# Two-layer transformer trunk: differential attention, grouped-query attention, token-mixing unit and gated feed-forward

A Trainium2 kernel in Tile, and a series of changes to it. Each change is traced through the code, then its result is given.

The kernel keeps 512 tokens of width 1024 in `X`, with a transposed high/low float32r copy in `XT`, and runs two layers of four input projections, a token-mixing branch, two attention branches, an output projection and a gated feed-forward. Weight panels, apart from `out` panels 0 to 3, which `load_out_ac` puts into `XT`, are loaded in the fixed sequence `order`: `prefetch` takes two slots of `free` per panel, and `done` gives them back after the last matmul that reads the panel. TensorE sums into eight PSUM banks `B[0]` to `B[7]`, ScalarE and VectorE evacuate them, and GPSIMD does some SBUF-only arithmetic. Large SBUF tiles share tags such as `r0`, `va` and `we` with one buffer each, so a tag's next tile gets its slot only when every access of the previous tile has finished. The framework derives all waits from the order in which the code reads and writes each tile.

## The inputs

The reference program's inputs, by name, type and shape:

~~~text
x: float32 [1, 512, 1024]
w_in: float32 [2, 1024, 2048]
w_out: float32 [2, 1024, 1024]
lam_qk: float32 [2, 4, 32]
a_subln_g: float32 [2, 64]
b_q_norm_g: float32 [2, 64]
b_k_norm_g: float32 [2, 64]
c_ln_g: float32 [2, 256]
c_ln_b: float32 [2, 256]
c_w_s: float32 [2, 4, 128, 128]
c_b_s: float32 [2, 4, 128]
ln1_g: float32 [2, 1024]
ln1_b: float32 [2, 1024]
w_gate: float32 [2, 1024, 2816]
w_up: float32 [2, 1024, 2816]
w_down: float32 [2, 2816, 1024]
ln2_g: float32 [2, 1024]
ln2_b: float32 [2, 1024]
~~~

## The kernel

This version passes the check below.

~~~python
import math
import os
import numpy as np
import concourse.bacc as bacc
import concourse.bass as bass
import concourse.tile as tile
from concourse import mybir
from concourse.bass_utils import run_bass_kernel_spmd
from concourse.masks import make_identity
F32 = mybir.dt.float32
F32R = mybir.dt.float32r
AF = mybir.ActivationFunctionType
ALU = mybir.AluOpType
AX = mybir.AxisListType
PSUM = bass.MemoryType.PSUM
P = 128
D = 1024
T = 512
NT = T // P
DEPTH = 2
FFN = 2816
NF = FFN // P
KD = D // P
EPS = 1e-5
ALPHA = (2 * DEPTH) ** 0.25
NTAIL = 3
def r(ap):
    return ap.bitcast(F32R)
class Trunk:
    def __init__(self, nc, tc, dram, pool, psum):
        self.nc, self.tc, self.d, self.pool = nc, tc, dram, pool
        sb = lambda name, n: pool.tile([P, n], F32, name=name)
        self.X = sb("X", NT * D).rearrange("p (t d) -> p t d", t=NT)
        self.XT = sb("XT", 2 * KD * T)
        self.xT = [self.XT[:, i * KD * T:(i + 1) * KD * T].rearrange("p (k t) -> p k t", k=KD) for i in range(2)]
        self.GB = sb("GB", 2 * D)
        self.nring, self.nraw = 8, 2
        RING = sb("RING", self.nring * 1024)
        self.ring = [RING[:, i * 1024:(i + 1) * 1024] for i in range(self.nring)]
        RAW = sb("RAW", self.nraw * 1024)
        self.raw = [RAW[:, i * 1024:(i + 1) * 1024] for i in range(self.nraw)]
        self.rawi = 0
        self.ident = sb("ident", P)
        self.identr = sb("identr", P)
        self.tabs = sb("tabs", 4 * NT * 64)
        self.st = st = sb("st", 480)
        self.banks = [psum.tile([P, T], F32, name=f"bank{i}") for i in range(8)]
        make_identity(nc, self.ident)
        nc.vector.tensor_copy(out=r(self.identr), in_=self.ident)
        self.mhalf = st[:, 0:8]
        nc.vector.memset(self.mhalf, -0.5)
        tab = self.tabs.rearrange("p (a t d) -> p a t d", a=4, t=NT)
        self.cosA, self.sinA, self.cosB, self.sinB = (tab[:, i] for i in range(4))
    def region(self, tag, name, n):
        return self.pool.tile([P, n], F32, tag=tag, name=name)
    def start_layer(self, l):
        self.mixAC = self.region("r0", f"mixAC{l}", 4096).rearrange("p (h k t) -> p h k t", h=2, k=4)
        rope = self.region("r1a", f"rope{l}", 2048).rearrange("p (i t) -> p i t", i=4)
        self.t1, self.t2, self.sq = [rope[:, 0], rope[:, 1]], rope[:, 2], rope[:, 3]
        self.nat = self.region("r1b", f"nat{l}", 2048)
        self.qkA = [self.region(f"qk{i}", f"qkA{i}{l}", 4096).rearrange("p (a m t) -> p a m t", a=2, m=4) for i in range(2)]
        self.kT = self.region("kT", f"kT{l}", 2048).rearrange("p (a t) -> p a t", a=4)
        va = self.region("va", f"va{l}", 2048)
        self.V = va[:, 0:1536].rearrange("p (t d) -> p t d", t=NT)
        self.oT = va[:, 1536:2048]
        we = self.region("we", f"we{l}", 6144)
        self.E = we[:, 4096:6144]
        self.tk = [self.E[:, 256 * i:256 * (i + 1)].rearrange("p (t d) -> p t d", t=NT) for i in range(2)]
        ht = lambda off, n: we[:, off:off + n]
        self.Wall = ht(0, 4096)
        self.W = [ht(2048 * i, 2048).rearrange("p (k q) -> p k q", k=NT) for i in range(2)]
        self.uv = ht(0, 2048).rearrange("p (t d) -> p t d", t=NT)
        self.vn = ht(2048, 1024).rearrange("p (t d) -> p t d", t=NT)
        self.co = ht(3072, 1024).rearrange("p (t d) -> p t d", t=NT)
    def start_q_b(self, l):
        self.qTB = self.region("qk0", f"qTB{l}", 4096).rearrange("p (h t) -> p h t", h=8)
    def start_mix_b(self, l):
        self.mixB = [self.region(t, f"mixB{t}{l}", 2048).rearrange("p (k t) -> p k t", k=4) for t in ("r1a", "r1b")]
    def start_ffn(self, l):
        slots = []
        for tag, n in (("r0", 4096), ("r1a", 2048), ("r1b", 2048), ("qk0", 4096), ("qk1", 4096), ("kT", 2048), ("we", 6144)):
            t = self.region(tag, f"ffn{tag}{l}", n)
            slots += [t[:, i * 1024:(i + 1) * 1024] for i in range(n // 1024)]
        self.hT, self.extra = slots[:NF], slots[NF:]
        self.SG = self.region("va", f"sg{l}", 2048)
    def mix(self, kk):
        if kk < 4:
            return [self.mixAC[:, i, kk] for i in range(2)]
        return [self.mixB[i][:, kk - 4] for i in range(2)]
    def mm(self, out, lhs, rhs, start, stop):
        nc = self.nc
        lh, ll = r(lhs[0]), r(lhs[1])
        rh, rl = r(rhs[0]), r(rhs[1])
        nc.tensor.matmul(out, lh, rh, start=start, stop=False)
        nc.tensor.matmul(out, lh, rl, start=False, stop=False)
        nc.tensor.matmul(out, ll, rh, start=False, stop=stop)
    def put(self, dst, src):
        nc = self.nc
        nc.scalar.copy(out=r(dst[0]), in_=src)
        nc.vector.tensor_tensor(out=r(dst[1]), in0=src, in1=dst[0], op=ALU.subtract)
    def load(self, src, slots, raw=None):
        nc = self.nc
        hi, lo = slots
        if raw is None:
            raw = self.raw[self.rawi % self.nraw]
            self.rawi += 1
        nc.sync.dma_start(out=raw, in_=src)
        self.put([hi, lo], raw)
        return [hi, lo]
def build(nc, tc, d, ctx_pools):
    pool, psum = ctx_pools
    k = Trunk(nc, tc, d, pool, psum)
    NS = 2
    X, xT, B, st, ident = k.X, k.xT, k.banks, k.st, k.ident
    ACT, DVE, POOL, PE, SYNC = nc.scalar, nc.vector, nc.gpsimd, nc.tensor, nc.sync
    stp = [8]
    def small(n):
        if stp[0] + n > st.shape[1]:
            stp[0] = 8
        a = st[:, stp[0]:stp[0] + n]
        stp[0] += n
        return a
    def rsqrt(out, src, n):
        POOL.tensor_tensor(out=out, in0=src, in1=k.mhalf[:, 0:n], op=ALU.pow)
    order = []
    for l in range(DEPTH):
        for p in range(4):
            for i in range(4):
                order.append(("in", l, p, i))
        for i in (4, 5, 6, 7):
            order.append(("out", l, i))
        for j in range(NF):
            order.append(("gu", l, j, 0))
            order.append(("gu", l, j, 1))
        for j in range(NF):
            order.append(("dn", l, j))
    src = {}
    for key in order + [("out", l, i) for l in range(DEPTH) for i in range(4)]:
        if key[0] == "in":
            src[key] = d["w_in"][key[1], key[2], key[3]]
        elif key[0] == "out":
            src[key] = d["w_out"][key[1], key[2]]
        elif key[0] == "gu":
            src[key] = d["w_gu"][key[1], key[2], key[3]]
        else:
            src[key] = d["w_dn"][key[1], key[2]]
    free = list(k.ring)
    held = {}
    nxt = [0]
    def prefetch():
        while nxt[0] < len(order) and len(free) >= NS:
            key = order[nxt[0]]
            nxt[0] += 1
            s = [free.pop(0) for _ in range(NS)]
            held[key] = (k.load(src[key], s), s)
    def need(key):
        if key not in held:
            prefetch()
        return held[key][0]
    def done(key):
        free.extend(held.pop(key)[1])
        prefetch()
    def load_out_ac(l):
        xs = [k.XT[:, i * 1024:(i + 1) * 1024] for i in range(4 * NS)]
        for i in range(4):
            held[("out", l, i)] = (k.load(src[("out", l, i)], xs[NS * i:NS * i + NS]), [])
    def residual(tb, banks, scale):
        for n in range(2):
            xs = X[:, tb, n * T:(n + 1) * T]
            if scale is None:
                DVE.tensor_tensor(out=xs, in0=xs, in1=banks[n], op=ALU.add)
            else:
                DVE.scalar_tensor_tensor(out=xs, in0=xs, scalar=scale, in1=banks[n], op0=ALU.mult, op1=ALU.add)
    def layer_norm(tb):
        bs = small(12).rearrange("p (a c) -> p a c", a=2)
        for n in range(2):
            DVE.bn_stats(out=bs[:, n], in_=X[:, tb, n * T:(n + 1) * T])
        mv = small(2)
        DVE.bn_aggr(out=mv, in_=bs)
        ve = small(1)
        DVE.tensor_scalar_add(out=ve, in0=mv[:, 1:2], scalar1=EPS)
        rs = small(1)
        rsqrt(rs, ve, 1)
        xs = X[:, tb]
        DVE.scalar_tensor_tensor(out=xs, in0=xs, scalar=mv[:, 0:1], in1=k.GB[:, 0:D], op0=ALU.subtract, op1=ALU.mult)
        DVE.scalar_tensor_tensor(out=xs, in0=xs, scalar=rs, in1=k.GB[:, D:2 * D], op0=ALU.mult, op1=ALU.add)
    def transpose_x(tb, banks):
        for hf in range(2):
            for c in range(4):
                kk = hf * 4 + c
                PE.transpose(banks[hf][:, c * P:(c + 1) * P], X[:, tb, kk * P:(kk + 1) * P], ident)
            k.put([x[:, hf * 4:hf * 4 + 4, tb * P:(tb + 1) * P] for x in xT],
                  banks[hf].rearrange("p (c t) -> p c t", c=4))
    def load_gb(l, which):
        SYNC.dma_start(out=k.GB[:, 0:D], in_=d[f"ln{which}_g"][l:l + 1, :].broadcast_to([P, D]))
        SYNC.dma_start(out=k.GB[:, D:2 * D], in_=d[f"ln{which}_b"][l:l + 1, :].broadcast_to([P, D]))
    k.start_layer(0)
    raws = k.raw + [k.E[:, 0:1024], k.E[:, 1024:2048]]
    for c in range(KD):
        raw = k.Wall[:, c * T:(c + 1) * T]
        SYNC.dma_start(out=raw, in_=d["xT"][c])
        k.put([x[:, c] for x in xT], raw)
        if c % 2 == 0:
            i = c // 2
            key = ("in", 0, 0, i)
            s = [free.pop(0) for _ in range(NS)]
            held[key] = (k.load(src[key], s, raws[i]), s)
            nxt[0] += 1
    SYNC.dma_start(out=k.tabs, in_=d["tabs"])
    prefetch()
    for tb in range(NT):
        SYNC.dma_start(out=X[:, tb], in_=d["x"][tb * P:(tb + 1) * P, :])
    for l in range(DEPTH):
        if l > 0:
            k.start_layer(l)
        lam_init = 0.8 - 0.6 * math.exp(-0.3 * l)
        G = k.GB
        wsT = G[:, 0:512].rearrange("p (g q) -> p g q", g=4)
        clg, clb = G[:, 512:768], G[:, 768:1024]
        gq, gk, gsub = G[:, 1024:1088], G[:, 1088:1152], G[:, 1152:1216]
        lamq = G[:, 1216:1344]
        bs_ = G[:, 1344:1348]
        rt = G[:, 1408:1408 + 128].rearrange("p (a d) -> p a d", a=2)
        SYNC.dma_start(out=wsT, in_=d["c_w_sT"][l])
        SYNC.dma_start(out=clg, in_=d["c_ln_g"][l:l + 1, :].broadcast_to([P, 256]))
        SYNC.dma_start(out=clb, in_=d["c_ln_b"][l:l + 1, :].broadcast_to([P, 256]))
        SYNC.dma_start(out=gq, in_=d["b_q_norm_g"][l:l + 1, :].broadcast_to([P, 64]))
        SYNC.dma_start(out=gk, in_=d["b_k_norm_g"][l:l + 1, :].broadcast_to([P, 64]))
        SYNC.dma_start(out=gsub, in_=d["a_subln_g"][l:l + 1, :].broadcast_to([P, 64]))
        SYNC.dma_start(out=lamq, in_=d["lam_qk"][l:l + 1, :].broadcast_to([P, 128]))
        SYNC.dma_start(out=bs_, in_=d["c_b_sT"][l])
        def in_proj(p, banks, outer_tb, evac):
            keys = [("in", l, p, i) for i in range(4)]
            def w(kk):
                return [a[:, (kk % 2) * T:(kk % 2 + 1) * T] for a in need(keys[kk // 2])]
            def x_(kk, tb):
                return [a[:, kk, tb * P:(tb + 1) * P] for a in xT]
            if outer_tb:
                for tb in range(NT):
                    bk = B[banks[tb % len(banks)]]
                    for kk in range(KD):
                        k.mm(bk, x_(kk, tb), w(kk), kk == 0, kk == KD - 1)
                        if tb == NT - 1 and kk % 2 == 1:
                            done(keys[kk // 2])
                    evac(tb, bk)
            else:
                for kk in range(KD):
                    for tb in range(NT):
                        k.mm(B[banks[tb]], x_(kk, tb), w(kk), kk == 0, kk == KD - 1)
                    if kk % 2 == 1:
                        done(keys[kk // 2])
                for tb in range(NT):
                    evac(tb, B[banks[tb]])
        def evac_c(tb, bk):
            uv = k.uv[:, tb]
            ACT.activation(out=uv, in_=bk, func=AF.Gelu_apprx_tanh)
            v = uv[:, 256:512]
            bs = small(6)
            DVE.bn_stats(out=bs, in_=v)
            mv = small(2)
            DVE.bn_aggr(out=mv, in_=bs)
            ve = small(1)
            DVE.tensor_scalar_add(out=ve, in0=mv[:, 1:2], scalar1=EPS)
            rs = small(1)
            rsqrt(rs, ve, 1)
            DVE.scalar_tensor_tensor(out=v, in0=v, scalar=mv[:, 0:1], in1=clg, op0=ALU.subtract, op1=ALU.mult)
            DVE.scalar_tensor_tensor(out=k.vn[:, tb], in0=v, scalar=rs, in1=clb, op0=ALU.mult, op1=ALU.add)
        in_proj(0, [0, 1, 2, 5], l > 0, evac_c)
        pr = small(64)
        lq4 = lamq.rearrange("p (a b c) -> p a b c", a=2, b=2)
        DVE.tensor_tensor(out=pr.rearrange("p (a c) -> p a c", a=2), in0=lq4[:, :, 0], in1=lq4[:, :, 1], op=ALU.mult)
        sm = small(2)
        DVE.tensor_reduce(out=sm, in_=pr.rearrange("p (a c) -> p a c", a=2), op=ALU.add, axis=AX.X)
        tri = [0]
        def rbank():
            b = B[(3, 4, 5, 6, 7)[tri[0] % 5]]
            tri[0] += 1
            return b
        evi = [0]
        def move(out, src):
            evi[0] += 1
            if evi[0] % 2:
                ACT.copy(out=out, in_=src)
            else:
                DVE.tensor_copy(out=out, in_=src)
        def split(hi, lo, src):
            ACT.copy(out=r(hi), in_=src)
            DVE.tensor_tensor(out=r(lo), in0=src, in1=hi, op=ALU.subtract)
        def turn(out, src):
            PE.matmul(out, r(src), r(k.identr), start=True, stop=True)
        def evac_a(tb, bk):
            t1, t2 = k.t1[tb % 2], k.t2
            v4 = lambda t: t.rearrange("p (a m c) -> p a m c", a=2, m=8)
            v5 = lambda t: t.rearrange("p (a m h c) -> p a m h c", a=2, m=8, h=2)
            ca = k.cosA[:, tb].rearrange("p (a c) -> p a c", a=2).unsqueeze(2).broadcast_to([P, 2, 8, 32])
            sa = k.sinA[:, tb].rearrange("p (a h c) -> p a h c", a=2, h=2)
            DVE.tensor_tensor(out=v4(t1), in0=v4(bk), in1=ca, op=ALU.mult)
            for h in range(2):
                s_ = sa[:, :, h].unsqueeze(2).broadcast_to([P, 2, 8, 16])
                DVE.tensor_tensor(out=v5(t2)[:, :, :, h], in0=v5(bk)[:, :, :, 1 - h], in1=s_, op=ALU.mult)
            POOL.tensor_tensor(out=t1, in0=t1, in1=t2, op=ALU.add)
            nq = k.nat[:, 0:1024].rearrange("p (m e s c) -> p m e s c", m=8, e=2, s=2)
            nk = k.nat[:, 1024:2048].rearrange("p (m s e c) -> p m s e c", m=8, s=2, e=2)
            for a, hi, lo in ((0, nq[:, :, :, 0], nq[:, :, :, 1]), (1, nk[:, :, 0], nk[:, :, 1])):
                split(hi, lo, v4(t1)[:, a].unsqueeze(2).broadcast_to([P, 8, 2, 32]))
            for a in range(2):
                for i in range(2):
                    tbk = rbank()
                    for c in range(4):
                        o = (8 * a + 4 * i + c) * P
                        turn(tbk[:, c * P:(c + 1) * P], k.nat[:, o:o + P])
                    move(r(k.qkA[i][:, a, :, tb * P:(tb + 1) * P]), tbk.rearrange("p (c t) -> p c t", c=4))
        in_proj(1, [0, 1], True, evac_a)
        for g2 in range(2):
            mb = B[2]
            for gg in range(2):
                g = g2 * 2 + gg
                PE.matmul(mb[:, gg * 256:(gg + 1) * 256].rearrange("p (n d) -> p n d", n=NT),
                          wsT[:, g], k.vn[:, :, g * 64:(g + 1) * 64], start=True, stop=True)
                DVE.scalar_tensor_tensor(
                    out=k.co[:, :, g * 64:(g + 1) * 64],
                    in0=mb[:, gg * 256:(gg + 1) * 256].rearrange("p (n d) -> p n d", n=NT),
                    scalar=bs_[:, g:g + 1], in1=k.uv[:, :, g * 64:(g + 1) * 64], op0=ALU.add, op1=ALU.mult)
            tbk = rbank()
            for tb in range(NT):
                PE.transpose(tbk[:, tb * P:(tb + 1) * P], k.co[:, tb, g2 * P:(g2 + 1) * P], ident)
            k.put(k.mix(2 + g2), tbk)
        def rope_b(tb, src, nh, t1, t2, sq, cosg, sing):
            n = nh * 64
            t1, t2, sq = t1[:, 0:n], t2[:, 0:n], sq[:, 0:n]
            hd = lambda t: t.rearrange("p (h d) -> p h d", h=nh)
            ax = lambda t: t.rearrange("p (h a e c) -> p h a e c", h=nh, a=2, e=2)
            ACT.activation(out=sq, in_=src, func=AF.Square)
            ms = small(nh)
            DVE.tensor_reduce(out=ms, in_=hd(sq), op=ALU.add, axis=AX.X)
            me = small(nh)
            DVE.tensor_scalar(out=me, in0=ms, scalar1=1.0 / 64, scalar2=EPS, op0=ALU.mult, op1=ALU.add)
            rs = small(nh)
            rsqrt(rs, me, nh)
            DVE.tensor_tensor(out=hd(t1), in0=hd(src), in1=cosg.unsqueeze(1).broadcast_to([P, nh, 64]), op=ALU.mult)
            sg = sing.rearrange("p (a e c) -> p a e c", a=2, e=2)
            for e in range(2):
                DVE.tensor_tensor(out=ax(t2)[:, :, :, e], in0=ax(src)[:, :, :, 1 - e],
                                  in1=sg[:, :, e].unsqueeze(1).broadcast_to([P, nh, 2, 16]), op=ALU.mult)
            POOL.tensor_tensor(out=t1, in0=t1, in1=t2, op=ALU.add)
            DVE.tensor_tensor(out=hd(t1), in0=hd(t1), in1=rs.unsqueeze(2).broadcast_to([P, nh, 64]), op=ALU.mult)
            return t1
        def gain_tabs(g, scale, dst_c, dst_s):
            gv = g.rearrange("p (a e c) -> p a e c", a=2, e=2)
            rg = rt[:, 0]
            rv = rg.rearrange("p (a e c) -> p a e c", a=2, e=2)
            for e in range(2):
                POOL.tensor_scalar_mul(out=rv[:, :, e], in0=gv[:, :, 1 - e], scalar1=scale)
            gs = rt[:, 1]
            POOL.tensor_scalar_mul(out=gs, in0=g, scalar1=scale)
            POOL.tensor_tensor(out=dst_c, in0=k.cosB, in1=gs.unsqueeze(1).broadcast_to([P, NT, 64]), op=ALU.mult)
            POOL.tensor_tensor(out=dst_s, in0=k.sinB, in1=rg.unsqueeze(1).broadcast_to([P, NT, 64]), op=ALU.mult)
        tq = [G[:, 1536 + 256 * i:1536 + 256 * (i + 1)].rearrange("p (t d) -> p t d", t=NT) for i in range(2)]
        tk = k.tk
        gain_tabs(gk, 1.0, tk[0], tk[1])
        gain_tabs(gq, 64 ** -0.5, tq[0], tq[1])
        def evac_b(tb, bk):
            ACT.copy(out=k.V[:, tb], in_=bk[:, 0:384])
            t = rope_b(tb, bk[:, 384:512], 2, k.t1[tb % 2], k.t2, k.sq, tk[0][:, tb], tk[1][:, tb])
            n = k.nat[:, (tb % 2) * 512:(tb % 2) * 512 + 512]
            nk = n.rearrange("p (j s e d) -> p j s e d", j=2, s=2, e=2)
            split(nk[:, :, 0], nk[:, :, 1], t.rearrange("p (j d) -> p j d", j=2).unsqueeze(2).broadcast_to([P, 2, 2, 64]))
            tbk = rbank()
            for c in range(4):
                turn(tbk[:, c * P:(c + 1) * P], n[:, c * P:(c + 1) * P])
            move(r(k.kT[:, :, tb * P:(tb + 1) * P]), tbk.rearrange("p (c t) -> p c t", c=4))
        in_proj(2, [0, 1], True, evac_b)
        le = small(2)
        ACT.activation(out=le, in_=sm, func=AF.Exp)
        nl = small(1)
        DVE.scalar_tensor_tensor(out=nl, in0=le[:, 1:2], scalar=-lam_init, in1=le[:, 0:1], op0=ALU.add, op1=ALU.subtract)
        gs1 = small(64)
        DVE.tensor_scalar_mul(out=gs1, in0=gsub, scalar1=1.0 - lam_init)
        Sb = [5, 6, 7]
        sbi = [0]
        def sbank():
            b = B[Sb[sbi[0] % 3]]
            sbi[0] += 1
            return b
        tbi = [0]
        def tbank():
            b = B[3 + tbi[0] % 2]
            tbi[0] += 1
            return b
        E = k.E
        ei = 0
        for hp in range(2):
            qk = k.qkA[hp]
            s0s = small(8)
            s0v = s0s.rearrange("p (t h) -> p t h", t=NT)
            for qb in range(NT):
                for hh in range(2):
                    e = [E[:, (2 * (ei % 2) + m) * T:(2 * (ei % 2) + m + 1) * T] for m in range(2)]
                    ei += 1
                    ss = [s0v[:, qb, hh:hh + 1], small(1)]
                    for m in range(2):
                        S = sbank()
                        PE.matmul(S, r(qk[:, 0, 2 * hh + m, qb * P:(qb + 1) * P]), r(qk[:, 1, 2 * hh + m]), start=True, stop=True)
                        nm = small(1)
                        DVE.tensor_reduce(out=nm, in_=S, op=ALU.max, axis=AX.X, negate=True)
                        ACT.activation(out=e[m], in_=S, func=AF.Exp, bias=nm, accum_out=ss[m])
                    r1 = small(1)
                    DVE.reciprocal(out=r1, in_=ss[1])
                    c = small(1)
                    DVE.scalar_tensor_tensor(out=c, in0=ss[0], scalar=nl, in1=r1, op0=ALU.mult, op1=ALU.mult)
                    DVE.scalar_tensor_tensor(out=e[0], in0=e[1], scalar=c, in1=e[0], op0=ALU.mult, op1=ALU.add)
                    tbk = tbank()
                    for kb in range(NT):
                        PE.transpose(tbk[:, kb * P:(kb + 1) * P], e[0][:, kb * P:(kb + 1) * P], ident)
                    ACT.copy(out=k.W[hh][:, :, qb * P:(qb + 1) * P], in_=tbk.rearrange("p (k q) -> p k q", k=NT))
            r0 = small(8)
            DVE.reciprocal(out=r0, in_=s0s)
            pv = B[2]
            for kb in range(NT):
                for hh in range(2):
                    h = 2 * hp + hh
                    PE.matmul(pv[64 * hh:64 * hh + 64, :], k.V[:, kb, h * 64:(h + 1) * 64], k.W[hh][:, kb],
                              start=kb == 0, stop=kb == NT - 1)
            oT = k.oT
            ACT.copy(out=oT, in_=pv)
            tbk = tbank()
            for tb in range(NT):
                PE.transpose(tbk[:, tb * P:(tb + 1) * P], oT[:, tb * P:(tb + 1) * P], ident)
            v3 = lambda t: t.rearrange("p (a d) -> p a d", a=8)
            bc = lambda t: t.unsqueeze(2).broadcast_to([P, 8, 64])
            DVE.tensor_tensor(out=v3(oT), in0=v3(tbk), in1=bc(r0), op=ALU.mult)
            ACT.activation(out=tbk, in_=oT, func=AF.Square)
            ms = small(8)
            DVE.tensor_reduce(out=ms, in_=v3(tbk), op=ALU.add, axis=AX.X)
            me = small(8)
            DVE.tensor_scalar(out=me, in0=ms, scalar1=1.0 / 64, scalar2=EPS, op0=ALU.mult, op1=ALU.add)
            rs = small(8)
            rsqrt(rs, me, 8)
            DVE.tensor_tensor(out=v3(oT), in0=v3(oT), in1=bc(rs), op=ALU.mult)
            DVE.tensor_tensor(out=v3(oT), in0=v3(oT), in1=gs1.unsqueeze(1).broadcast_to([P, 8, 64]), op=ALU.mult)
            tbk = tbank()
            for tb in range(NT):
                PE.transpose(tbk[:, tb * P:(tb + 1) * P], oT[:, tb * P:(tb + 1) * P], ident)
            k.put(k.mix(hp), tbk)
        k.start_q_b(l)
        def evac_q(tb, bk):
            t = rope_b(tb, bk, 8, k.t1[tb % 2], k.t2, k.sq, tq[0][:, tb], tq[1][:, tb])
            n = k.nat[:, (tb % 2) * 1024:(tb % 2) * 1024 + 1024]
            nq = n.rearrange("p (h s d) -> p h s d", h=8, s=2)
            split(nq[:, :, 0], nq[:, :, 1], t.rearrange("p (h d) -> p h d", h=8))
            for i in range(2):
                tbk = tbank()
                for c in range(4):
                    turn(tbk[:, c * P:(c + 1) * P], n[:, (4 * i + c) * P:(4 * i + c + 1) * P])
                move(r(k.qTB[:, 4 * i:4 * i + 4, tb * P:(tb + 1) * P]), tbk.rearrange("p (c t) -> p c t", c=4))
        in_proj(3, [0, 1], True, evac_q)
        load_out_ac(l)
        k.start_mix_b(l)
        load_gb(l, 1)
        def attn_b(qb):
            pv = B[2]
            for j in range(2):
                wT = k.W[j].rearrange("p k (c q) -> p k c q", c=4)
                for c in range(4):
                    S = sbank()
                    for i in range(2):
                        PE.matmul(S, r(k.qTB[:, 2 * c + j, qb * P:(qb + 1) * P]), r(k.kT[:, 2 * j + i]), start=i == 0, stop=i == 1)
                    nm = small(1)
                    DVE.tensor_reduce(out=nm, in_=S, op=ALU.max, axis=AX.X, negate=True)
                    p_ = E[:, c * T:(c + 1) * T]
                    s_ = small(1)
                    ACT.activation(out=p_, in_=S, func=AF.Exp, bias=nm, accum_out=s_)
                    rs = small(1)
                    DVE.reciprocal(out=rs, in_=s_)
                    DVE.tensor_scalar_mul(out=p_, in0=p_, scalar1=rs)
                    tbk = tbank()
                    for kb in range(NT):
                        PE.transpose(tbk[:, kb * P:(kb + 1) * P], p_[:, kb * P:(kb + 1) * P], ident)
                    ACT.copy(out=wT[:, :, c], in_=tbk.rearrange("p (k q) -> p k q", k=NT))
            for kb in range(NT):
                for j in range(2):
                    PE.matmul(pv[64 * j:64 * j + 64, :], k.V[:, kb, 256 + j * 64:256 + (j + 1) * 64], k.W[j][:, kb],
                              start=kb == 0, stop=kb == NT - 1)
            k.put([m[:, :, qb * P:(qb + 1) * P] for m in k.mixB], pv.rearrange("p (c q) -> p c q", c=4))
        def w_out(tb, ks, scale, last):
            for n in range(2):
                for kk in ks:
                    w = need(("out", l, kk))
                    k.mm(B[n], [m[:, tb * P:(tb + 1) * P] for m in k.mix(kk)], [a[:, n * T:(n + 1) * T] for a in w],
                         kk == ks[0], kk == ks[-1])
            residual(tb, [B[0], B[1]], scale)
            if last:
                for kk in ks:
                    done(("out", l, kk))
        AC, BB = (0, 1, 2, 3), (4, 5, 6, 7)
        def finish1(tb):
            w_out(tb, BB, None, tb == NT - 1)
            layer_norm(tb)
            transpose_x(tb, [B[3], B[4]])
        attn_b(0)
        w_out(0, AC, ALPHA, False)
        w_out(1, AC, ALPHA, False)
        attn_b(1)
        w_out(2, AC, ALPHA, False)
        w_out(3, AC, ALPHA, True)
        attn_b(2)
        finish1(0)
        attn_b(3)
        finish1(1)
        finish1(2)
        finish1(3)
        load_gb(l, 2)
        k.start_ffn(l)
        hT = k.hT
        pairs = [(0, 1), (5, 6), (2, 7), (3, 4)]
        def gate_up(j, bk, toks):
            for a in range(2):
                w = need(("gu", l, j, a))
                for kk in range(KD):
                    k.mm(B[bk[a]][:, toks], [q[:, kk * P:(kk + 1) * P] for q in w], [x[:, kk, toks] for x in xT],
                         kk == 0, kk == KD - 1)
        def hidden(j, bk):
            sg = k.SG[:, (j % 2) * T:(j % 2 + 1) * T]
            ACT.activation(out=sg, in_=B[bk[0]], func=AF.Silu)
            DVE.tensor_tensor(out=sg, in0=sg, in1=B[bk[1]], op=ALU.mult)
            k.put([hT[j][:, 0:T], hT[j][:, T:2 * T]], sg)
        early = slice(0, 3 * P)
        late = slice(3 * P, T)
        for j in range(2):
            gate_up(j, pairs[j % 4], early)
        for j in range(2):
            gate_up(j, pairs[j % 4], late)
            done(("gu", l, j, 0))
            done(("gu", l, j, 1))
            hidden(j, pairs[j % 4])
        for j in range(2, NF):
            gate_up(j, pairs[j % 4], slice(0, T))
            done(("gu", l, j, 0))
            done(("gu", l, j, 1))
            hidden(j, pairs[j % 4])
        dbank = [[2, 7], [3, 4], [0, 1], [5, 6]]
        first = [pairs[(NF - 4) % 4], pairs[(NF - 3) % 4], pairs[(NF - 2) % 4], pairs[(NF - 1) % 4]]
        dbank = [list(p) for p in first]
        def down(j, tb, n):
            w = need(("dn", l, j))
            hp = [hT[j][:, i * T + tb * P:i * T + (tb + 1) * P] for i in range(NS)]
            k.mm(B[dbank[tb][n]], hp, [a[:, n * T:(n + 1) * T] for a in w], j == 0, j == NF - 1)
        for j in range(NF - NTAIL):
            for tb in range(NT):
                for n in range(2):
                    down(j, tb, n)
            done(("dn", l, j))
        for tb in range(NT):
            for n in range(2):
                for j in range(NF - NTAIL, NF):
                    down(j, tb, n)
            if tb == NT - 1:
                for j in range(NF - NTAIL, NF):
                    done(("dn", l, j))
            bk = [B[dbank[tb][0]], B[dbank[tb][1]]]
            residual(tb, bk, ALPHA)
            layer_norm(tb)
            if l == DEPTH - 1:
                SYNC.dma_start(out=d["out"][tb * P:(tb + 1) * P, :], in_=X[:, tb])
            else:
                transpose_x(tb, bk)
def rope_tables():
    def cs(pos, dim):
        inv = (1.0 / (np.float32(10000.0) ** (np.arange(0, dim, 2, dtype=np.float32) / np.float32(dim)))).astype(np.float32)
        ang = pos.astype(np.float32)[:, None] * inv[None, :]
        ang = np.concatenate([ang, ang], axis=-1)
        sgn = np.concatenate([-np.ones(dim // 2, np.float32), np.ones(dim // 2, np.float32)])
        return np.cos(ang).astype(np.float32), (np.sin(ang) * sgn).astype(np.float32)
    t = np.arange(T)
    ca, sa = cs(t, 32)
    cr, sr = cs(t // 64, 32)
    cc, sc = cs(t % 64, 32)
    s = np.float32(32 ** -0.5)
    tabs = [np.concatenate([ca * s, ca], 1), np.concatenate([sa * s, sa], 1),
            np.concatenate([cr, cc], 1), np.concatenate([sr, sc], 1)]
    a = np.stack(tabs).reshape(4, NT, P, 64)
    return np.ascontiguousarray(a.transpose(2, 0, 1, 3).reshape(P, 4 * NT * 64).astype(np.float32))
def lay_out(i):
    c = np.ascontiguousarray
    x = np.asarray(i["x"])[0]
    L = DEPTH
    w = np.asarray(i["w_in"])
    bq = w[:, :, 768:1280].reshape(L, D, 2, 4, 64).transpose(0, 1, 3, 2, 4).reshape(L, D, 512)
    panels = [w[:, :, 1536:2048], w[:, :, 0:512],
              np.concatenate([w[:, :, 512:768], w[:, :, 1408:1536], w[:, :, 1280:1408]], 2), bq]
    w_in = np.stack(panels, 1).reshape(L, 4, 4, 2, P, T).transpose(0, 1, 2, 4, 3, 5).reshape(L, 4, 4, P, 1024)
    wo = np.asarray(i["w_out"])
    wb = wo[:, 256:768].reshape(L, 2, 4, 64, D).transpose(0, 2, 1, 3, 4).reshape(L, 512, D)
    w_out = np.concatenate([wo[:, 0:256], wo[:, 768:1024], wb], 1).reshape(L, KD, P, D)
    gu = np.stack([np.asarray(i["w_gate"]), np.asarray(i["w_up"])], 1)
    w_gu = gu.reshape(L, 2, KD, P, NF, P).transpose(0, 4, 1, 3, 2, 5).reshape(L, NF, 2, P, 1024)
    w_dn = np.asarray(i["w_down"]).reshape(L, NF, P, D)
    f = lambda n: np.asarray(i[n])
    return {
        "x": c(x), "xT": c(x.T.reshape(KD, P, T)), "w_in": c(w_in), "w_out": c(w_out), "w_gu": c(w_gu), "w_dn": c(w_dn),
        "tabs": rope_tables(), "lam_qk": c(f("lam_qk").reshape(L, 128)), "a_subln_g": c(f("a_subln_g")),
        "b_q_norm_g": c(f("b_q_norm_g")), "b_k_norm_g": c(f("b_k_norm_g")), "c_ln_g": c(f("c_ln_g")),
        "c_ln_b": c(f("c_ln_b")), "c_w_sT": c(f("c_w_s").transpose(0, 3, 1, 2)), "c_b_sT": c(f("c_b_s").transpose(0, 2, 1)),
        "ln1_g": c(f("ln1_g")), "ln1_b": c(f("ln1_b")), "ln2_g": c(f("ln2_g")), "ln2_b": c(f("ln2_b")),
    }
def kernel(**inputs):
    arrays = lay_out(inputs)
    nc = bacc.Bacc("TRN2", target_bir_lowering=False, num_devices=1)
    d = {n: nc.dram_tensor(n, a.shape, mybir.dt.from_np(a.dtype), kind="ExternalInput").ap() for n, a in arrays.items()}
    d["out"] = nc.dram_tensor("out", (T, D), F32, kind="ExternalOutput").ap()
    with tile.TileContext(nc) as tc:
        with tc.tile_pool(name="sb", bufs=1) as pool, tc.tile_pool(name="ps", bufs=1, space=PSUM) as psum:
            build(nc, tc, d, (pool, psum))
    res = run_bass_kernel_spmd(nc, [arrays], core_ids=[0])
    return res.results[0]["out"].reshape(1, T, D)
~~~

## The check

Each version is built for the chip and then run in the instruction-level simulator with its race detector on. The run must end, and the outputs must be finite and agree with the reference within bounds. A version can fail by a data race (a PSUM bank conflict among them), a semaphore race, a deadlock, NaN or inf, wrong values, a read of memory that it has not written, or a refusal by the build. The simulator fills memory that was never written with NaN and refuses most reads of bytes that still belong to an earlier tile. Tile gives a tile its slot at its first write; tiles of one tag take their slots in the order in which the code first writes them, while other ready work may be reordered; a deadlock over slots is found when the kernel is built.

## Change 1, to the kernel above

~~~diff
--- before.py
+++ after.py
@@ -273,7 +273,7 @@
         DVE.tensor_reduce(out=sm, in_=pr.rearrange("p (a c) -> p a c", a=2), op=ALU.add, axis=AX.X)
         tri = [0]
         def rbank():
-            b = B[(3, 4, 5, 6, 7)[tri[0] % 5]]
+            b = B[(3, 4, 5, 6)[tri[0] % 4]]
             tri[0] += 1
             return b
         evi = [0]
@@ -309,8 +309,8 @@
                     for c in range(4):
                         o = (8 * a + 4 * i + c) * P
                         turn(tbk[:, c * P:(c + 1) * P], k.nat[:, o:o + P])
-                    move(r(k.qkA[i][:, a, :, tb * P:(tb + 1) * P]), tbk.rearrange("p (c t) -> p c t", c=4))
-        in_proj(1, [0, 1], True, evac_a)
+                    ACT.copy(out=r(k.qkA[i][:, a, :, tb * P:(tb + 1) * P]), in_=tbk.rearrange("p (c t) -> p c t", c=4))
+        in_proj(1, [0, 1, 2, 7], True, evac_a)
         for g2 in range(2):
             mb = B[2]
             for gg in range(2):
~~~

This change drops B[7] from the `rbank` rotation, gives `in_proj(1, ...)` the four banks 0, 1, 2 and 7, and replaces `move` by `ACT.copy` for the writes of `k.qkA`. Two things are to be checked: whether B[2] and B[7] are evacuated by `evac_a` before `mb` and `sbank` write them again, and whether no bank that `rbank` hands out holds an unfinished projection sum.

`in_proj(1, ...)` runs with `outer_tb` set, so blocks 0 to 3 sum into B[0], B[1], B[2] and B[7]. `evac_a` reads its bank in three `DVE.tensor_tensor` instructions, one over `v4(bk)` and two over `v5(bk)`; after them it no longer reads that bank. For blocks 2 and 3 those reads are issued before the `mb` matmuls write B[2] and before the first `sbank` call, which stands behind `in_proj(2, [0, 1], True, evac_b)`. Each bank is one tracked tile, so the later matmul waits for the recorded reads. Both banks are drained first.

`rbank` now cycles B[3] to B[6]. `evac_a` calls it four times per block, 16 times in all, and each call's four `turn` matmuls are followed by an `ACT.copy` out of that bank, so a bank's return four calls later waits for its copy. The sets {3, 4, 5, 6} and {0, 1, 2, 7} share no bank. B[5], which `in_proj(0, [0, 1, 2, 5], ...)` used for block 3, was read by the Gelu of `evac_c` earlier. No open sum is overwritten.

Verdict: it passes the check.

Result: the version passed the check.

## Change 2, on top of change 1

~~~diff
--- before.py
+++ after.py
@@ -23,7 +23,7 @@
 KD = D // P
 EPS = 1e-5
 ALPHA = (2 * DEPTH) ** 0.25
-NTAIL = 3
+NTAIL = 5
 def r(ap):
     return ap.bitcast(F32R)
 class Trunk:
@@ -65,7 +65,6 @@
         self.oT = va[:, 1536:2048]
         we = self.region("we", f"we{l}", 6144)
         self.E = we[:, 4096:6144]
-        self.tk = [self.E[:, 256 * i:256 * (i + 1)].rearrange("p (t d) -> p t d", t=NT) for i in range(2)]
         ht = lambda off, n: we[:, off:off + n]
         self.Wall = ht(0, 4096)
         self.W = [ht(2048 * i, 2048).rearrange("p (k q) -> p k q", k=NT) for i in range(2)]
@@ -147,23 +146,28 @@
     free = list(k.ring)
     held = {}
     nxt = [0]
+    spare = []
     def prefetch():
-        while nxt[0] < len(order) and len(free) >= NS:
+        while nxt[0] < len(order):
             key = order[nxt[0]]
+            pool_ = spare if key[0] == "dn" and len(spare) >= NS else free
+            if len(pool_) < NS:
+                break
             nxt[0] += 1
-            s = [free.pop(0) for _ in range(NS)]
-            held[key] = (k.load(src[key], s), s)
+            s = [pool_.pop(0) for _ in range(NS)]
+            held[key] = (k.load(src[key], s), s, pool_)
     def need(key):
         if key not in held:
             prefetch()
         return held[key][0]
     def done(key):
-        free.extend(held.pop(key)[1])
+        _, s, pool_ = held.pop(key)
+        pool_.extend(s)
         prefetch()
     def load_out_ac(l):
         xs = [k.XT[:, i * 1024:(i + 1) * 1024] for i in range(4 * NS)]
         for i in range(4):
-            held[("out", l, i)] = (k.load(src[("out", l, i)], xs[NS * i:NS * i + NS]), [])
+            held[("out", l, i)] = (k.load(src[("out", l, i)], xs[NS * i:NS * i + NS]), [], free)
     def residual(tb, banks, scale):
         for n in range(2):
             xs = X[:, tb, n * T:(n + 1) * T]
@@ -204,7 +208,7 @@
             i = c // 2
             key = ("in", 0, 0, i)
             s = [free.pop(0) for _ in range(NS)]
-            held[key] = (k.load(src[key], s, raws[i]), s)
+            held[key] = (k.load(src[key], s, raws[i]), s, free)
             nxt[0] += 1
     SYNC.dma_start(out=k.tabs, in_=d["tabs"])
     prefetch()
@@ -356,7 +360,7 @@
             POOL.tensor_tensor(out=dst_c, in0=k.cosB, in1=gs.unsqueeze(1).broadcast_to([P, NT, 64]), op=ALU.mult)
             POOL.tensor_tensor(out=dst_s, in0=k.sinB, in1=rg.unsqueeze(1).broadcast_to([P, NT, 64]), op=ALU.mult)
         tq = [G[:, 1536 + 256 * i:1536 + 256 * (i + 1)].rearrange("p (t d) -> p t d", t=NT) for i in range(2)]
-        tk = k.tk
+        tk = [G[:, 256 * i:256 * (i + 1)].rearrange("p (t d) -> p t d", t=NT) for i in range(2)]
         gain_tabs(gk, 1.0, tk[0], tk[1])
         gain_tabs(gq, 64 ** -0.5, tq[0], tq[1])
         def evac_b(tb, bk):
@@ -369,7 +373,6 @@
             for c in range(4):
                 turn(tbk[:, c * P:(c + 1) * P], n[:, c * P:(c + 1) * P])
             move(r(k.kT[:, :, tb * P:(tb + 1) * P]), tbk.rearrange("p (c t) -> p c t", c=4))
-        in_proj(2, [0, 1], True, evac_b)
         le = small(2)
         ACT.activation(out=le, in_=sm, func=AF.Exp)
         nl = small(1)
@@ -388,15 +391,16 @@
             tbi[0] += 1
             return b
         E = k.E
-        ei = 0
-        for hp in range(2):
+        ei = [0]
+        r0 = [None, None]
+        def attn_a(hp):
             qk = k.qkA[hp]
             s0s = small(8)
             s0v = s0s.rearrange("p (t h) -> p t h", t=NT)
             for qb in range(NT):
                 for hh in range(2):
-                    e = [E[:, (2 * (ei % 2) + m) * T:(2 * (ei % 2) + m + 1) * T] for m in range(2)]
-                    ei += 1
+                    e = [E[:, (2 * (ei[0] % 2) + m) * T:(2 * (ei[0] % 2) + m + 1) * T] for m in range(2)]
+                    ei[0] += 1
                     ss = [s0v[:, qb, hh:hh + 1], small(1)]
                     for m in range(2):
                         S = sbank()
@@ -413,8 +417,9 @@
                     for kb in range(NT):
                         PE.transpose(tbk[:, kb * P:(kb + 1) * P], e[0][:, kb * P:(kb + 1) * P], ident)
                     ACT.copy(out=k.W[hh][:, :, qb * P:(qb + 1) * P], in_=tbk.rearrange("p (k q) -> p k q", k=NT))
-            r0 = small(8)
-            DVE.reciprocal(out=r0, in_=s0s)
+            r0[hp] = small(8)
+            DVE.reciprocal(out=r0[hp], in_=s0s)
+        def attn_a_out(hp):
             pv = B[2]
             for kb in range(NT):
                 for hh in range(2):
@@ -428,7 +433,7 @@
                 PE.transpose(tbk[:, tb * P:(tb + 1) * P], oT[:, tb * P:(tb + 1) * P], ident)
             v3 = lambda t: t.rearrange("p (a d) -> p a d", a=8)
             bc = lambda t: t.unsqueeze(2).broadcast_to([P, 8, 64])
-            DVE.tensor_tensor(out=v3(oT), in0=v3(tbk), in1=bc(r0), op=ALU.mult)
+            DVE.tensor_tensor(out=v3(oT), in0=v3(tbk), in1=bc(r0[hp]), op=ALU.mult)
             ACT.activation(out=tbk, in_=oT, func=AF.Square)
             ms = small(8)
             DVE.tensor_reduce(out=ms, in_=v3(tbk), op=ALU.add, axis=AX.X)
@@ -442,6 +447,11 @@
             for tb in range(NT):
                 PE.transpose(tbk[:, tb * P:(tb + 1) * P], oT[:, tb * P:(tb + 1) * P], ident)
             k.put(k.mix(hp), tbk)
+        attn_a(0)
+        in_proj(2, [0, 1], True, evac_b)
+        attn_a_out(0)
+        attn_a(1)
+        attn_a_out(1)
         k.start_q_b(l)
         def evac_q(tb, bk):
             t = rope_b(tb, bk, 8, k.t1[tb % 2], k.t2, k.sq, tq[0][:, tb], tq[1][:, tb])
@@ -512,6 +522,7 @@
         load_gb(l, 2)
         k.start_ffn(l)
         hT = k.hT
+        spare.extend(k.extra)
         pairs = [(0, 1), (5, 6), (2, 7), (3, 4)]
         def gate_up(j, bk, toks):
             for a in range(2):
@@ -549,6 +560,7 @@
             for tb in range(NT):
                 for n in range(2):
                     down(j, tb, n)
+            spare.append(hT[j])
             done(("dn", l, j))
         for tb in range(NT):
             for n in range(2):
@@ -557,6 +569,7 @@
             if tb == NT - 1:
                 for j in range(NF - NTAIL, NF):
                     done(("dn", l, j))
+                spare.clear()
             bk = [B[dbank[tb][0]], B[dbank[tb][1]]]
             residual(tb, bk, ALPHA)
             layer_norm(tb)
~~~

This change issues `attn_a(0)` before `in_proj(2, ...)`, moves `tk` into `GB`, raises `NTAIL` to 5 and loads some `dn` panels into a `spare` list. Two things are to be checked: whether each slot in `spare` has had its last read as `hT` and belongs to a live tile when reloaded, and whether `tk`, `r0[0]` and `k.W` keep their values from write to last read.

`spare` starts a layer with the two `k.extra` slots. When the down loop begins, panel 0 sits there and panels 1 to 4 in the eight ring slots. `hT[j]` is appended only after all eight `down(j, tb, n)` calls, so a load into it waits for those reads. Stepping both lists, panel 21 is loaded at the `done` of `j` = 11, so `hT[0]` to `hT[11]` are the only hidden slots reused, and panels 17 to 21 are all held for the tail. `spare.clear()` follows the tail's last `done`, so no slot outlives its layer's tiles.

`tk` covers columns 0 to 511 of `GB`. `wsT` lay there, and its matmuls are issued before `gain_tabs`; the next writer is `load_gb(l, 1)`, after `evac_b`. Between the write and the read of `r0[0]`, `evac_b` takes 4 × 6 = 24 of the 472 ring columns of `st`, so it survives. `evac_b` writes `V`, `kT`, `nat`, `t1`, `t2` and `sq`, none in the `we` tile, and `attn_a_out(0)` reads `k.W` before `attn_a(1)` rewrites it.

Verdict: it passes the check.

Result: the version passed the check.

## Change 3, on top of change 2

~~~diff
--- before.py
+++ after.py
@@ -65,6 +65,7 @@
         self.oT = va[:, 1536:2048]
         we = self.region("we", f"we{l}", 6144)
         self.E = we[:, 4096:6144]
+        self.tk = [self.E[:, 256 * i:256 * (i + 1)].rearrange("p (t d) -> p t d", t=NT) for i in range(2)]
         ht = lambda off, n: we[:, off:off + n]
         self.Wall = ht(0, 4096)
         self.W = [ht(2048 * i, 2048).rearrange("p (k q) -> p k q", k=NT) for i in range(2)]
@@ -360,7 +361,7 @@
             POOL.tensor_tensor(out=dst_c, in0=k.cosB, in1=gs.unsqueeze(1).broadcast_to([P, NT, 64]), op=ALU.mult)
             POOL.tensor_tensor(out=dst_s, in0=k.sinB, in1=rg.unsqueeze(1).broadcast_to([P, NT, 64]), op=ALU.mult)
         tq = [G[:, 1536 + 256 * i:1536 + 256 * (i + 1)].rearrange("p (t d) -> p t d", t=NT) for i in range(2)]
-        tk = [G[:, 256 * i:256 * (i + 1)].rearrange("p (t d) -> p t d", t=NT) for i in range(2)]
+        tk = k.tk
         gain_tabs(gk, 1.0, tk[0], tk[1])
         gain_tabs(gq, 64 ** -0.5, tq[0], tq[1])
         def evac_b(tb, bk):
~~~

This change places the key gain tables `tk` in the first 512 columns of `k.E` instead of in `GB`. Two things are to be checked: whether the tables that `gain_tabs` writes to `tk` are intact in `k.E` when `evac_b` reads them, and whether columns 0 to 511 of `GB`, which hold `wsT`, keep their contents as long as they are read.

`k.tk` is `E[:, 0:256]` and `E[:, 256:512]`. The `gain_tabs(gk, 1.0, tk[0], tk[1])` call fills them before `attn_a(0)`, and `evac_b` reads `tk[0][:, tb]` and `tk[1][:, tb]` inside `in_proj(2, ...)`, which is issued after `attn_a(0)`. In between, `attn_a(0)` runs eight passes over `qb` and `hh`. Whenever `ei[0]` is even, `e[0]` is `E[:, 0:512]`: the `AF.Exp` activation writes it, and `DVE.scalar_tensor_tensor(out=e[0], ...)` rewrites it. This happens for `ei[0]` = 0, 2, 4 and 6.

The accesses are ordered as the code writes them, so there is no race, but `rope_b` reads what pass 6 left there: unnormalised attention weights of query block 3, head 0. It multiplies the branch-B keys by those in place of the cosine and sine gains, in all four token blocks and in both layers. `k.kT` is wrong, and so are the scores of `attn_b`.

Columns 0 to 511 of `GB` now hold only `wsT`, last read by the `mb` matmuls and next overwritten by `load_gb(l, 1)`. That place holds; the output values are wrong through `tk`.

Verdict: it gives wrong values.

Result: the version gave wrong values.

~~~text
output 0 (1, 512, 1024): relative error 2.401e-01 (under 2e-2 is asked for); farthest at (0, 119, 241): -0.3326118588447571 for 0.8431463837623596
~~~

## Change 4, on top of change 2

~~~diff
--- before.py
+++ after.py
@@ -23,7 +23,7 @@
 KD = D // P
 EPS = 1e-5
 ALPHA = (2 * DEPTH) ** 0.25
-NTAIL = 5
+NTAIL = 3
 def r(ap):
     return ap.bitcast(F32R)
 class Trunk:
@@ -65,6 +65,7 @@
         self.oT = va[:, 1536:2048]
         we = self.region("we", f"we{l}", 6144)
         self.E = we[:, 4096:6144]
+        self.tk = [self.E[:, 256 * i:256 * (i + 1)].rearrange("p (t d) -> p t d", t=NT) for i in range(2)]
         ht = lambda off, n: we[:, off:off + n]
         self.Wall = ht(0, 4096)
         self.W = [ht(2048 * i, 2048).rearrange("p (k q) -> p k q", k=NT) for i in range(2)]
~~~

This change sets `NTAIL` back to 3 and defines a `self.tk` view of `self.E` in `start_layer`. Two things are to be checked: whether the `tk` that `gain_tabs` writes and `evac_b` reads lies in storage that `attn_a(0)` leaves alone, and whether `spare` and `free` keep every `dn` panel available, without reusing an `hT` slot still to be read, at the shorter tail.

The name that `gain_tabs` and `evac_b` use is the local `tk` in `build`, still `G[:, 256 * i:256 * (i + 1)]`, columns 0 to 511 of `GB`. `self.tk` only adds a view of `self.E`, and no line of this version reads or writes `k.tk`. `attn_a(0)` writes `E`, `k.W`, columns of `st` and PSUM banks, none of them in `GB`. The next write to those columns is `load_gb(l, 1)`, after `in_proj(3, ...)`, so the tables last until `evac_b` has read them.

With a tail of 3, the main loop runs `j` from 0 to 18. When it starts, panel 0 is in the two `k.extra` slots and panels 1 to 4 are in the ring. Each step appends one `hT[j]` after its eight `down` calls and returns two panel slots to their list. Counted through, panel 21 is drawn at `j` = 11, so all 22 panels have been loaded before the tail begins, and 19, 20 and 21 stay in `held` through it. Only `hT[0]` to `hT[11]` are reloaded, each behind its last `down`, and `spare.clear()` ends the layer.

Verdict: it passes the check.

Result: the version passed the check.

## Change 5, on top of change 2

~~~diff
--- before.py
+++ after.py
@@ -54,15 +54,14 @@
     def region(self, tag, name, n):
         return self.pool.tile([P, n], F32, tag=tag, name=name)
     def start_layer(self, l):
-        self.mixAC = self.region("r0", f"mixAC{l}", 4096).rearrange("p (h k t) -> p h k t", h=2, k=4)
         rope = self.region("r1a", f"rope{l}", 2048).rearrange("p (i t) -> p i t", i=4)
         self.t1, self.t2, self.sq = [rope[:, 0], rope[:, 1]], rope[:, 2], rope[:, 3]
         self.nat = self.region("r1b", f"nat{l}", 2048)
         self.qkA = [self.region(f"qk{i}", f"qkA{i}{l}", 4096).rearrange("p (a m t) -> p a m t", a=2, m=4) for i in range(2)]
-        self.kT = self.region("kT", f"kT{l}", 2048).rearrange("p (a t) -> p a t", a=4)
-        va = self.region("va", f"va{l}", 2048)
-        self.V = va[:, 0:1536].rearrange("p (t d) -> p t d", t=NT)
-        self.oT = va[:, 1536:2048]
+        self.early = []
+        for tag, n in (("r0", 4), ("kT", 2), ("va", 2)):
+            t = self.region(tag, f"early{tag}{l}", n * 1024)
+            self.early += [t[:, i * 1024:(i + 1) * 1024] for i in range(n)]
         we = self.region("we", f"we{l}", 6144)
         self.E = we[:, 4096:6144]
         ht = lambda off, n: we[:, off:off + n]
@@ -71,6 +70,12 @@
         self.uv = ht(0, 2048).rearrange("p (t d) -> p t d", t=NT)
         self.vn = ht(2048, 1024).rearrange("p (t d) -> p t d", t=NT)
         self.co = ht(3072, 1024).rearrange("p (t d) -> p t d", t=NT)
+    def start_mix_a(self, l):
+        self.mixAC = self.region("r0", f"mixAC{l}", 4096).rearrange("p (h k t) -> p h k t", h=2, k=4)
+        self.kT = self.region("kT", f"kT{l}", 2048).rearrange("p (a t) -> p a t", a=4)
+        va = self.region("va", f"va{l}", 2048)
+        self.V = va[:, 0:1536].rearrange("p (t d) -> p t d", t=NT)
+        self.oT = va[:, 1536:2048]
     def start_q_b(self, l):
         self.qTB = self.region("qk0", f"qTB{l}", 4096).rearrange("p (h t) -> p h t", h=8)
     def start_mix_b(self, l):
@@ -93,18 +98,18 @@
         nc.tensor.matmul(out, lh, rh, start=start, stop=False)
         nc.tensor.matmul(out, lh, rl, start=False, stop=False)
         nc.tensor.matmul(out, ll, rh, start=False, stop=stop)
-    def put(self, dst, src):
+    def put(self, dst, src, low=None):
         nc = self.nc
         nc.scalar.copy(out=r(dst[0]), in_=src)
-        nc.vector.tensor_tensor(out=r(dst[1]), in0=src, in1=dst[0], op=ALU.subtract)
-    def load(self, src, slots, raw=None):
+        (low or nc.vector).tensor_tensor(out=r(dst[1]), in0=src, in1=dst[0], op=ALU.subtract)
+    def load(self, src, slots, raw=None, on_pool=False):
         nc = self.nc
         hi, lo = slots
         if raw is None:
             raw = self.raw[self.rawi % self.nraw]
             self.rawi += 1
         nc.sync.dma_start(out=raw, in_=src)
-        self.put([hi, lo], raw)
+        self.put([hi, lo], raw, nc.gpsimd if on_pool else nc.vector)
         return [hi, lo]
 def build(nc, tc, d, ctx_pools):
     pool, psum = ctx_pools
@@ -126,7 +131,7 @@
         for p in range(4):
             for i in range(4):
                 order.append(("in", l, p, i))
-        for i in (4, 5, 6, 7):
+        for i in range(8):
             order.append(("out", l, i))
         for j in range(NF):
             order.append(("gu", l, j, 0))
@@ -134,7 +139,7 @@
         for j in range(NF):
             order.append(("dn", l, j))
     src = {}
-    for key in order + [("out", l, i) for l in range(DEPTH) for i in range(4)]:
+    for key in order:
         if key[0] == "in":
             src[key] = d["w_in"][key[1], key[2], key[3]]
         elif key[0] == "out":
@@ -146,28 +151,29 @@
     free = list(k.ring)
     held = {}
     nxt = [0]
-    spare = []
+    spare, xfree, efree = [], [], []
     def prefetch():
         while nxt[0] < len(order):
             key = order[nxt[0]]
             pool_ = spare if key[0] == "dn" and len(spare) >= NS else free
+            if key[0] == "out" and key[2] < 4:
+                pool_ = xfree
+            elif key[0] == "in" and key[2] == 1:
+                pool_ = efree
             if len(pool_) < NS:
                 break
             nxt[0] += 1
             s = [pool_.pop(0) for _ in range(NS)]
-            held[key] = (k.load(src[key], s), s, pool_)
+            held[key] = (k.load(src[key], s, on_pool=key[0] == "out" and key[2] >= 4), s, pool_)
     def need(key):
         if key not in held:
             prefetch()
         return held[key][0]
     def done(key):
         _, s, pool_ = held.pop(key)
-        pool_.extend(s)
+        if pool_ is spare or pool_ is free:
+            pool_.extend(s)
         prefetch()
-    def load_out_ac(l):
-        xs = [k.XT[:, i * 1024:(i + 1) * 1024] for i in range(4 * NS)]
-        for i in range(4):
-            held[("out", l, i)] = (k.load(src[("out", l, i)], xs[NS * i:NS * i + NS]), [], free)
     def residual(tb, banks, scale):
         for n in range(2):
             xs = X[:, tb, n * T:(n + 1) * T]
@@ -199,6 +205,7 @@
         SYNC.dma_start(out=k.GB[:, 0:D], in_=d[f"ln{which}_g"][l:l + 1, :].broadcast_to([P, D]))
         SYNC.dma_start(out=k.GB[:, D:2 * D], in_=d[f"ln{which}_b"][l:l + 1, :].broadcast_to([P, D]))
     k.start_layer(0)
+    efree.extend(k.early)
     raws = k.raw + [k.E[:, 0:1024], k.E[:, 1024:2048]]
     for c in range(KD):
         raw = k.Wall[:, c * T:(c + 1) * T]
@@ -217,6 +224,8 @@
     for l in range(DEPTH):
         if l > 0:
             k.start_layer(l)
+            efree.extend(k.early)
+            prefetch()
         lam_init = 0.8 - 0.6 * math.exp(-0.3 * l)
         G = k.GB
         wsT = G[:, 0:512].rearrange("p (g q) -> p g q", g=4)
@@ -315,6 +324,7 @@
                         turn(tbk[:, c * P:(c + 1) * P], k.nat[:, o:o + P])
                     ACT.copy(out=r(k.qkA[i][:, a, :, tb * P:(tb + 1) * P]), in_=tbk.rearrange("p (c t) -> p c t", c=4))
         in_proj(1, [0, 1, 2, 7], True, evac_a)
+        k.start_mix_a(l)
         for g2 in range(2):
             mb = B[2]
             for gg in range(2):
@@ -464,7 +474,8 @@
                     turn(tbk[:, c * P:(c + 1) * P], n[:, (4 * i + c) * P:(4 * i + c + 1) * P])
                 move(r(k.qTB[:, 4 * i:4 * i + 4, tb * P:(tb + 1) * P]), tbk.rearrange("p (c t) -> p c t", c=4))
         in_proj(3, [0, 1], True, evac_q)
-        load_out_ac(l)
+        xfree.extend(k.XT[:, i * 1024:(i + 1) * 1024] for i in range(8))
+        prefetch()
         k.start_mix_b(l)
         load_gb(l, 1)
         def attn_b(qb):
@@ -535,8 +546,8 @@
             ACT.activation(out=sg, in_=B[bk[0]], func=AF.Silu)
             DVE.tensor_tensor(out=sg, in0=sg, in1=B[bk[1]], op=ALU.mult)
             k.put([hT[j][:, 0:T], hT[j][:, T:2 * T]], sg)
-        early = slice(0, 3 * P)
-        late = slice(3 * P, T)
+        early = slice(0, 2 * P)
+        late = slice(2 * P, T)
         for j in range(2):
             gate_up(j, pairs[j % 4], early)
         for j in range(2):
~~~

This change loads the panel-1 `in` weights into early tiles of tags `r0`, `kT` and `va`, adds `start_mix_a`, draws four `out` panels from `xfree`, and splits `early` and `late` at 2 * P. Two things are to be checked: whether each early tile's last access precedes the first write of its tag's next tile, and whether `prefetch` and `done` keep `efree` and `xfree` slots out of later loads.

The early tiles give 4 + 2 + 2 = 8 slots, exactly the four panels `("in", l, 1, i)`. After the loads themselves, only the matmuls of `in_proj(1, ...)` read them. The next tiles of `r0`, `kT` and `va` are first written after that: `mixAC` by `k.put(k.mix(2 + g2), tbk)`, `kT` and `V` by `evac_b`. None of the early readers needs those later tiles, so each slot passes on without a circle. In layer 1 the early tiles follow the `start_ffn` tiles, whose last accesses are issued before `k.start_layer(l)`.

`prefetch` pops all eight `efree` slots and all eight `xfree` slots once per layer, and `done` extends a list only when it is `spare` or `free`. So within a layer early and `XT` slots reach no other panel. The eight ring slots still carry panels of `p` = 0, 2 and 3 in turn.

`early` and `late` split 512 columns at 256. The late group's `start` matmul on the same bank clears written bits but not data, as the Trainium skill's PSUM page states, and the early columns are complete by then. Both halves survive to `hidden`.

Verdict: it passes the check.

Result: the version passed the check.

## Change 6, on top of change 2

~~~diff
--- before.py
+++ after.py
@@ -277,7 +277,7 @@
         DVE.tensor_reduce(out=sm, in_=pr.rearrange("p (a c) -> p a c", a=2), op=ALU.add, axis=AX.X)
         tri = [0]
         def rbank():
-            b = B[(3, 4, 5, 6)[tri[0] % 4]]
+            b = B[(3, 4, 5, 6, 7)[tri[0] % 5]]
             tri[0] += 1
             return b
         evi = [0]
@@ -313,8 +313,8 @@
                     for c in range(4):
                         o = (8 * a + 4 * i + c) * P
                         turn(tbk[:, c * P:(c + 1) * P], k.nat[:, o:o + P])
-                    ACT.copy(out=r(k.qkA[i][:, a, :, tb * P:(tb + 1) * P]), in_=tbk.rearrange("p (c t) -> p c t", c=4))
-        in_proj(1, [0, 1, 2, 7], True, evac_a)
+                    move(r(k.qkA[i][:, a, :, tb * P:(tb + 1) * P]), tbk.rearrange("p (c t) -> p c t", c=4))
+        in_proj(1, [0, 1], True, evac_a)
         for g2 in range(2):
             mb = B[2]
             for gg in range(2):
~~~

This change returns B[7] to the `rbank` rotation, uses `move` again for `k.qkA`, and runs `in_proj(1, ...)` on banks 0 and 1 only. Two things are to be checked: whether B[7], handed out by both `rbank` and `sbank`, is drained before each new use around `attn_a(0)` and `evac_b`, and whether `evac_a` finishes reading B[0] and B[1] before the next token block overwrites them.

`rbank` is called 16 times in `evac_a`, twice in the token-mixing loop and four times in `evac_b`. With five banks, the last bank handed out before `attn_a(0)` is B[5], and `evac_b` gets B[6], B[7], B[3] and B[4]. `attn_a(0)` calls `sbank` 16 times over B[5], B[6] and B[7]. Each `S` is read by `DVE.tensor_reduce` and by the `AF.Exp` activation before the next call, and each bank from `rbank` by `move` or `k.put`. Every bank is one tracked tile, so the `turn` matmuls of `evac_b` into B[7] wait for the last `AF.Exp` read there, and `attn_a(1)` in turn waits for the `move`.

In `in_proj(1, [0, 1], ...)`, block `tb` uses `banks[tb % 2]`. Block 2 opens B[0] with `start` set, and `evac_a(0, ...)` has already issued its three `DVE.tensor_tensor` reads of that bank; B[1] and block 3 stand alike. The remaining steps of `evac_a` read `t1`, `t2`, `k.nat` and `k.identr` in SBUF and banks from `rbank`. `rbank` never returns 0 or 1, so a projection sum stays alone until it has been read.

Verdict: it passes the check.

Result: the version passed the check.

## Change 7, on top of change 2

~~~diff
--- before.py
+++ after.py
@@ -93,18 +93,18 @@
         nc.tensor.matmul(out, lh, rh, start=start, stop=False)
         nc.tensor.matmul(out, lh, rl, start=False, stop=False)
         nc.tensor.matmul(out, ll, rh, start=False, stop=stop)
-    def put(self, dst, src):
+    def put(self, dst, src, low=None):
         nc = self.nc
         nc.scalar.copy(out=r(dst[0]), in_=src)
-        nc.vector.tensor_tensor(out=r(dst[1]), in0=src, in1=dst[0], op=ALU.subtract)
-    def load(self, src, slots, raw=None):
+        (low or nc.vector).tensor_tensor(out=r(dst[1]), in0=src, in1=dst[0], op=ALU.subtract)
+    def load(self, src, slots, raw=None, on_pool=False):
         nc = self.nc
         hi, lo = slots
         if raw is None:
             raw = self.raw[self.rawi % self.nraw]
             self.rawi += 1
         nc.sync.dma_start(out=raw, in_=src)
-        self.put([hi, lo], raw)
+        self.put([hi, lo], raw, nc.gpsimd if on_pool else nc.vector)
         return [hi, lo]
 def build(nc, tc, d, ctx_pools):
     pool, psum = ctx_pools
@@ -126,7 +126,7 @@
         for p in range(4):
             for i in range(4):
                 order.append(("in", l, p, i))
-        for i in (4, 5, 6, 7):
+        for i in range(8):
             order.append(("out", l, i))
         for j in range(NF):
             order.append(("gu", l, j, 0))
@@ -134,7 +134,7 @@
         for j in range(NF):
             order.append(("dn", l, j))
     src = {}
-    for key in order + [("out", l, i) for l in range(DEPTH) for i in range(4)]:
+    for key in order:
         if key[0] == "in":
             src[key] = d["w_in"][key[1], key[2], key[3]]
         elif key[0] == "out":
@@ -146,28 +146,29 @@
     free = list(k.ring)
     held = {}
     nxt = [0]
-    spare = []
+    spare, xfree = [], []
     def prefetch():
         while nxt[0] < len(order):
             key = order[nxt[0]]
             pool_ = spare if key[0] == "dn" and len(spare) >= NS else free
+            if key[0] == "out" and key[2] < 4:
+                pool_ = xfree
             if len(pool_) < NS:
                 break
             nxt[0] += 1
             s = [pool_.pop(0) for _ in range(NS)]
-            held[key] = (k.load(src[key], s), s, pool_)
+            held[key] = (k.load(src[key], s, on_pool=key[0] in ("in", "out")), s, pool_)
     def need(key):
         if key not in held:
             prefetch()
         return held[key][0]
     def done(key):
-        _, s, pool_ = held.pop(key)
-        pool_.extend(s)
+        free.extend(held.pop(key)[1])
         prefetch()
     def load_out_ac(l):
         xs = [k.XT[:, i * 1024:(i + 1) * 1024] for i in range(4 * NS)]
         for i in range(4):
-            held[("out", l, i)] = (k.load(src[("out", l, i)], xs[NS * i:NS * i + NS]), [], free)
+            held[("out", l, i)] = (k.load(src[("out", l, i)], xs[NS * i:NS * i + NS]), [])
     def residual(tb, banks, scale):
         for n in range(2):
             xs = X[:, tb, n * T:(n + 1) * T]
@@ -208,7 +209,7 @@
             i = c // 2
             key = ("in", 0, 0, i)
             s = [free.pop(0) for _ in range(NS)]
-            held[key] = (k.load(src[key], s, raws[i]), s, free)
+            held[key] = (k.load(src[key], s, raws[i]), s)
             nxt[0] += 1
     SYNC.dma_start(out=k.tabs, in_=d["tabs"])
     prefetch()
@@ -464,7 +465,8 @@
                     turn(tbk[:, c * P:(c + 1) * P], n[:, (4 * i + c) * P:(4 * i + c + 1) * P])
                 move(r(k.qTB[:, 4 * i:4 * i + 4, tb * P:(tb + 1) * P]), tbk.rearrange("p (c t) -> p c t", c=4))
         in_proj(3, [0, 1], True, evac_q)
-        load_out_ac(l)
+        xfree.extend(k.XT[:, i * 1024:(i + 1) * 1024] for i in range(8))
+        prefetch()
         k.start_mix_b(l)
         load_gb(l, 1)
         def attn_b(qb):
~~~

This change puts all eight `out` panels in `order`, draws the first four from `xfree`, moves some low-half subtractions to GPSIMD, and has `done` return every slot to `free`. Two things are to be checked: whether every slot that `done` adds to `free` may hold any later panel until that panel's last read, and whether the `XT` slots are loaded only after `in_proj(3, ...)` has read `xT`.

`done` puts a finished panel's slots on `free`, whichever list they came from. In layer 0, `dn` panel 0 takes the two `k.extra` slots, the last 2048 columns of the `we` tile of `start_ffn`. With the `XT` slots added, `free` is eight panels deep, so panels 1 to 8 are also loaded before the down loop. At `j` = 0 panel 9 takes the extra slots. At `j` = 9 panel 21 is already loaded, so `("in", 1, 0, 0)` takes them, and its `done` passes them to `("in", 1, 3, 1)`.

The Gelu of `evac_c` makes the first write of layer 1's `we` tile. With one buffer, it waits for the old tile's last access, among them the `in_proj(3, ...)` matmuls over that panel. Those write B[0] behind `in_proj(1, ...)`, whose first matmul into B[0] waits for that same Gelu to read it. The circle is closed.

`xfree` does stay empty until `in_proj(3, ...)` is issued. Afterwards `gu` panels (0, 0) to (1, 1) land in `XT` and `transpose_x` overwrites them, a second fault; the deadlock is met first, during the build.

Verdict: it deadlocks.

Result: the version deadlocked.

~~~text
DeadlockException: Deadlock detected!
Tile we1_3977 (needed by I-4010, InstActivation from kernel.py::261) is waiting for a slot of tag 'we' of pool 'sb' (bufs=1); all of that tag's slots are held by ffnwe0_1903.
If the tiles on a line above must be live at the same time, raise bufs= for their tag or give some of them another tag.
  line 626, in kernel: with tile.TileContext(nc) as tc:
~~~

## Change 8, on top of change 2

~~~diff
--- before.py
+++ after.py
@@ -560,7 +560,6 @@
             for tb in range(NT):
                 for n in range(2):
                     down(j, tb, n)
-            spare.append(hT[j])
             done(("dn", l, j))
         for tb in range(NT):
             for n in range(2):
@@ -569,7 +568,6 @@
             if tb == NT - 1:
                 for j in range(NF - NTAIL, NF):
                     done(("dn", l, j))
-                spare.clear()
             bk = [B[dbank[tb][0]], B[dbank[tb][1]]]
             residual(tb, bk, ALPHA)
             layer_norm(tb)
~~~

This change stops adding `hT[j]` to `spare` after each main-loop `down` step and removes `spare.clear()` at the layer's end. Two things are to be checked: whether `free` and `spare` together hold enough slots for all `NTAIL` panels of the tail at once, and whether every slot in `spare` belongs to the current layer's tiles when a `dn` panel is loaded into it.

A tail of five panels needs ten slots. The ring gives eight and the two `k.extra` slots complete them: panels 0, 5, 10, 15 and 20 use `spare`, the others `free`, and each `done` returns two slots for the panel five places on. Panel 21 is loaded at the `done` of `j` = 16, so panels 17 to 21 are all in `held` when the tail begins. The first place holds.

At the end of layer 0, `done(("dn", l, j))` for panel 20 puts its two slots back on `spare`, where they stay. They are columns of layer 0's `ffn` tile of tag `we`. In layer 1, `spare.extend(k.extra)` appends two new slots behind them, and `pop(0)` gives panel `("dn", 1, 0)` the old pair.

So the old `we` tile has accesses at least up to the `down(0, ...)` matmuls of layer 1. Those need layer 1's `hT[0]`, hence its `w_out`, hence `k.mix(2)`, computed from `k.co` in layer 1's own `we` tile. That tile is first written by the Gelu of `evac_c`, which waits for the tag's only slot. Neither side can proceed.

Verdict: it deadlocks.

Result: the version deadlocked.

~~~text
DeadlockException: Deadlock detected!
Tile we1_3950 (needed by I-3983, InstActivation from kernel.py::260) is waiting for a slot of tag 'we' of pool 'sb' (bufs=1); all of that tag's slots are held by ffnwe0_1891.
If the tiles on a line above must be live at the same time, raise bufs= for their tag or give some of them another tag.
  line 622, in kernel: with tile.TileContext(nc) as tc:
~~~
